# A change to a kernel

A Trainium2 kernel in raw Bass. Each change is traced through the code before it is run; then its result is given, and at the end why.

## The inputs

From the reference program:

~~~python
D_MODEL = 2048
BATCH = 1
SEQ = 256
DEPTH = 1
N_MIXERS = 4
HEAD_DIM = 128
N_HEADS = D_MODEL // HEAD_DIM
Q_BLOCK = 128
EPS = 1e-6
FOX_FGATE_BIAS = 2.0
MLA_Q_RANK = 512
MLA_KV_RANK = 512
MLA_NOPE = 128
MLA_ROPE = 64
MLA_V = 128
ROPE_THETA = 10000.0
SGU_CHUNK = 128
SGU_WIDTH = D_MODEL
SGU_GROUP_DIM = 128
SGU_GROUPS = SGU_WIDTH // SGU_GROUP_DIM
D_FF = 5632
CONV_WIDTH = 3
CHUNK = 64
HG_HEADS = 8
HG_DK = 128
HG_DV = 128
HG_WIDTH = HG_HEADS * HG_DV
AT_HEADS = 16
AT_DH = 64
AT_WIDTH = AT_HEADS * AT_DH
LEFT_CHUNKS = 8
BAND = (LEFT_CHUNKS + 1) * CHUNK
REL_CLIP = 256
N_REL = 2 * REL_CLIP + 1
D_FF_2 = 4 * D_MODEL
N_BRANCH = 2
D_IN = 4 * HG_WIDTH + 3 * AT_WIDTH + N_BRANCH * D_MODEL
SPLIT_POINTS = (HG_WIDTH, 2 * HG_WIDTH, 3 * HG_WIDTH, 4 * HG_WIDTH,
                4 * HG_WIDTH + AT_WIDTH, 4 * HG_WIDTH + 2 * AT_WIDTH, 4 * HG_WIDTH + 3 * AT_WIDTH)
_drawn_inputs = setup_inputs
def setup_inputs(seed=0):
    out = dict(first_inputs(seed))
    for name, value in second_inputs(seed + 1).items():
        if name != "x":
            out[name + "_2"] = value
    return out
def setup_inputs(seed=0):
    import zlib
    import numpy as np
    out = dict(_drawn_inputs(seed))
    spreads = {}
    factors = {'ffn_conv_b': 7.111,
     'hg_norm_w_2': 25.502,
     'rel_bias_2': 24.554,
     'norm_mix_w_2': 6.469,
     'norm_mlp_w_2': 16.437,
     'norm_final_w_2': 7.393}
    for name, (base, spread) in spreads.items():
        noise = np.random.default_rng([zlib.crc32(name.encode()), seed]).standard_normal(out[name].shape)
        drawn = base * np.exp(spread * noise) if base else spread * noise
        out[name] = __import__('jax').numpy.asarray(drawn.astype(out[name].dtype))
    for name, factor in factors.items():
        out[name] = (out[name] * factor).astype(out[name].dtype)
    return out
~~~

## The kernel

This version passes the check below. Parts that the changes do not touch are left out, as marked.

~~~python
from contextlib import ExitStack
import numpy as np
import concourse.bass as bass
from concourse import mybir
ALU = mybir.AluOpType
ACT = mybir.ActivationFunctionType
AX_X, AX_XY = mybir.AxisListType.X, mybir.AxisListType.XY
F32 = mybir.dt.float32
F32R = mybir.dt.float32r
U8 = mybir.dt.uint8
P = 128
T = 256
TT = T // P
D = 2048
KT = D // P
# ... lines 16 to 18 left out
JT = CW // P
RING = 4
AHEAD = RING - 1
SLOT_K = 2
SPC = KT // SLOT_K
NCH = D // CW
FOX_H = 16
GROUPS = FOX_H // JT
# ... lines 27 to 38 left out
G_MIX, G_FFN, G_MIX2, G_MLP2, G_FQ, G_FK, G_LB, G_END = 0, 16, 32, 48, 64, 65, 66, 82
# ... lines 40 to 68 left out
def build_program(nc, a, out):
    with ExitStack() as ctx:
# ... lines 71 to 77 left out
        A_hi, A_lo = sb("A_hi", [P, KT, T], F32R), sb("A_lo", [P, KT, T], F32R)
        B_hi, B_lo = sb("B_hi", [P, KT, T], F32R), sb("B_lo", [P, KT, T], F32R)
# ... lines 80 to 132 left out
        turned, turn_act, turn_dve = sem("turned"), sem("turn_act"), sem("turn_dve")
# ... lines 134 to 146 left out
        half_block, half_sent, half_back, half_scaled = (
            sem("half_block"), sem("half_sent"), sem("half_back"), sem("half_scaled"))
# ... lines 149 to 151 left out
        mixed_hi, mixed_lo = sem("mixed_hi"), sem("mixed_lo")
# ... lines 153 to 173 left out
        R7 = R6 + rounds(NCH * SPC)
        B7 = rounds(SPC + NCH * JT // SLOT_K)
        R_END = R7 + FFN2 * B7
        F1 = rounds(3 * SPC)
        U1 = rounds(2 * SPC)
        U2 = rounds(SPC)
        TN_X, TN_RES1, TN_VALUE, TN_DOWN1 = 0, 4, 8, 9
        TN_HG = TN_DOWN1 + 4
        TN_MERGE, TN_RES2, TN_FFN2 = TN_HG + 6, TN_HG + 10, TN_HG + 14
# ... lines 183 to 192 stand in the diff
                  + [4 * HG_W + k * AT_W + CW for k in range(3)] + GATE_COL[3:])
        HG_AT = [18, 54]
        AT_AT = [93, 137]
        def hg_step(p):
            for g, b in enumerate(HG_AT):
                if p == b:
                    return g, "turn_q", 0
                if p == b + 2:
                    return g, "turn_f", 0
# ... lines 202 to 208 left out
        def at_steps(p):
            steps = []
            for g, b in enumerate(AT_AT):
                for j in range(8):
                    for kind, at in (("mix", 2 * j + 5), ("turn_p", 2 * j + 3), ("score", 2 * j + 1)):
                        if p == b + at:
                            steps.append((kind, g, j))
                for j in range(0, 8, 2):
                    if p == b + 2 * j - 1:
# ... lines 218 to 224 stand in the diff
                    if p == begun[j] + after[kind]]
        stage_q, stage_k = unit(0), unit(1)
        v_sb, sq_sb = unit(2), unit(3)
        qT, kT = unit(4)[:, 0:T], unit(4)[:, T:2 * T]
        cum = unit(5)[0:FOX_H, 0:T]
        logf = unit(5)[:, 2 * T:2 * T + TT * FOX_H].rearrange("p (t c) -> p t c", t=TT)
        until = unit(5)[:, 3 * T:4 * T]
        fw_raw = unit(6)[:, 0:256]
        f_lin = unit(6)[0:2 * FOX_H, 320:320 + T]
        f_logit, f_abs = unit(6)[:, 256:288], unit(6)[:, 288:320]
        fw = C_hi[:, 0:2, :].rearrange("p j t -> p (j t)").rearrange("p (k n) -> p k n", k=KT)
        fw_hi, fw_lo = fw[:, :, 0:FOX_H], fw[:, :, FOX_H:2 * FOX_H]
        gates = scratch[:, 9:15, :].rearrange("p u c -> p (u c)").rearrange("p (h b c) -> p h b c", h=FOX_H, b=3)
        level_rows = unit(7)
        qk_rows = nc.dram_tensor("qk_rows", (2, P, 1024), F32, kind="Internal").ap()
        fox_x, fox_q, fox_k = unit(6), unit(8), unit(5)
        at_x, at_q, at_k = (unit(1), unit(0)), unit(13), unit(14)
        cum_rows = nc.dram_tensor("cum_rows", (FOX_H, 3, P), F32, kind="Internal").ap()
# ... lines 243 to 247 left out
        up_rows = nc.dram_tensor("up_rows", (P, 1024), F32, kind="Internal").ap()
        v_pad = scratch[:, 2:4, :].rearrange("p t (h d) -> p t h d", d=P)
        biased = scratch[:, 4:6, :].rearrange("p u c -> p (u c)").rearrange("p (h t) -> p h t", t=T)
        rel_rows = scratch[:, 11:13, :].rearrange("p u c -> p (u c)").rearrange("p (h t) -> p h t", t=T)
        q2T, k2T = unit(6)[:, 0:T], unit(6)[:, T:3 * T].rearrange("p (u t) -> p u t", u=2)
        h_q, h_k, run, rest = unit(4), unit(5), unit(6), unit(7)
        h_v, h_g = unit(8), unit(9)
        Z = [unit(10), unit(11)]
        near, far = unit(12), unit(13)[:, 0:CW]
# ... lines 257 to 262 stand in the diff
            return u.rearrange("p (b j t q) -> p t j b q", b=4, j=JT, t=TT)[:, t]
        def of_quads(u, j):
            return u.rearrange("p (a j t q) -> p j t a q", a=4, j=JT, t=TT)[:, j]
        def block_columns(u, t):
            return u.rearrange("p (b j t q) -> p t b j q", b=4, j=JT, t=TT)[:, t]
        def tokens(u):
            return u.rearrange("p (t a q) -> p t a q", t=TT, a=4)
        def from_quads(u):
            return u.rearrange("p (a m q) -> p m a q", a=4, m=JT * TT)
# ... lines 272 to 274 left out
        def _(sp):
# ... lines 276 to 304 left out
            for p, (c, k) in enumerate(OUT1):
# ... lines 306 to 352 left out
        def _(pe):
            def gemm(R, p, hi, lo, kp, banks, first, last, late=None, half=None):
                pe.wait_ge(w_lo_ready, RING * R + p + 1)
                ring = p % RING
                for t in range(TT):
                    if late and t == 1:
                        pe.wait_ge(*late)
                    for kk in range(SLOT_K):
# ... lines 361 to 365 left out
                        m = pe.matmul(o, lo[:, kt, ts], wh, start=False, stop=last and kk == SLOT_K - 1)
# ... lines 367 to 369 left out
            def turn(src, n):
                pe.wait_ge(turn_act, n)
                pe.wait_ge(turn_dve, n)
                for j in range(JT):
                    for t in range(TT):
                        m = pe.transpose(turn_ps[:, j * T + t * P:j * T + (t + 1) * P], src(t, j), ident)
                m.then_inc(turned, 1)
            def halves(u):
                return lambda t, j: u[:, t * CW + j * P:t * CW + (j + 1) * P]
            def chunk_of_resid(c):
                return lambda t, j: resid[:, t, c * CW + j * P:c * CW + (j + 1) * P]
            def turn_pair(j0, done):
                for j in (j0, j0 + 1):
                    for t in range(TT):
                        m = pe.transpose(acc[:, 4 + j, t * P:(t + 1) * P], chunk_of_resid(0)(t, j), ident)
# ... lines 385 to 391 left out
            def gemm_first():
                for kk in range(SLOT_K):
# ... lines 394 to 396 left out
                    for t in range(TT):
                        pe.matmul(acc[:, BK[0][t], :], A_hi[:, kk, t * P:(t + 1) * P], wh, start=kk == 0, stop=False)
                    pe.wait_ge((w0_lo, w_lo_ready)[kk], 1)
                    for t in range(TT):
                        pe.matmul(acc[:, BK[0][t], :], A_hi[:, kk, t * P:(t + 1) * P], wl, start=False, stop=False)
                    pe.wait_ge(early_lo, kk + 1)
                    for t in range(TT):
                        m = pe.matmul(acc[:, BK[0][t], :], A_lo[:, kk, t * P:(t + 1) * P], wh, start=False, stop=False)
# ... lines 405 to 411 left out
            def first_steps(p):
# ... lines 413 to 415 left out
                if p == 1:
                    pe.wait_ge(turn_dve, TN_X + 1)
                if p in (1, 2, 3):
                    pe.wait_ge(x_in[p], 16)
                    turn(chunk_of_resid(p), TN_X + p)
                if p in (2, 4):
                    pe.wait_ge(turn_dve, TN_X + 1 + p // 2)
                if p == 4:
                    turn_tabs()
                if p == 6:
                    pe.wait_ge(turn_dve, NCH)
                if p == 9:
                    pe.wait_ge(f_lo, 1)
                    pe.wait_ge(tabs_kept, 1)
                    o = acc[0:2 * FOX_H, 6, 0:T]
                    for kt in range(KT):
                        pe.matmul(o, fw[:, kt, :], A_hi[:, kt, :], start=kt == 0, stop=False)
                        m = pe.matmul(o, fw[:, kt, :], A_lo[:, kt, :], start=False, stop=kt == KT - 1)
                    m.then_inc(f_turned, 1)
                if p == 11:
                    pe.wait_ge(f_kept, 1)
                    for t in range(TT):
                        m = pe.transpose(acc[:, 6, T + 2 * t * FOX_H:T + 2 * (t + 1) * FOX_H],
                                         f_lin[:, t * P:(t + 1) * P], ident[0:2 * FOX_H, 0:2 * FOX_H])
# ... lines 440 to 442 left out
            def cumulate():
                pe.wait_ge(log_f, 1)
                pe.wait_ge(late_in, 16)
                pe.matmul(acc[0:FOX_H, 7, 0:T], logf[:, 0, :], until, start=True, stop=False)
                pe.matmul(acc[0:FOX_H, 7, P:T], logf[:, 1, :], until[:, 0:P], start=False, stop=True).then_inc(cum_turned, 1)
# ... lines 448 to 459 left out
            def fox_step(kind, g, j):
# ... lines 461 to 466 left out
                if kind == "mix":
                    pe.wait_ge(probs_kept, n + 1)
                    pe.wait_ge(mixed_lo, n)
                    pe.wait_ge(z1_out, 3 * g + 3)
                    v = halves(v_sb)
                    pe.matmul(acc[:, 5, 0:T], v(0, j), pT[:, 0:T], start=True, stop=False)
                    pe.matmul(acc[:, 5, P:T], v(1, j), pT[:, T:T + P], start=False, stop=True).then_inc(mixed, 1)
            def fox_pass(R, g, first=False):
                for p in range(3 * SPC):
# ... lines 476 to 490 left out
                    gemm(R, p, A_hi, A_lo, s, BK[c % 2], s == 0, s == SPC - 1, late, z1_half if s == SPC - 1 else None)
# ... lines 492 to 495 left out
            for p, (c, k) in enumerate(OUT1):
                for kind, j in fox_steps(p, last=True):
                    fox_step(kind, GROUPS - 1, j)
                late = None
                if k == 0:
                    if c == 0:
                        pe.wait_ge(z1_first, 3 * GROUPS)
                        late = z1_out, 3 * GROUPS
                    elif c > 1:
# ... lines 505 to 512 stand in the diff
                    c, s = divmod(p, SPC)
# ... lines 514 to 525 stand in the diff
            def downs(R, p0, banks, free, ready, steps=None, operand=(C_hi, C_lo)):
                for q in range(2 * NCH):
                    n, s = divmod(q, 2)
                    if steps:
                        steps(q)
                    if q == 0:
                        pe.wait_ge(*ready)
                    if s == 0 and free[n]:
                        pe.wait_ge(*free[n])
# ... lines 535 to 539 left out
            def last_value(q):
                if q == 2:
                    pe.wait_ge(up1_out, 2 * FFN1)
                    turn(halves(up_q), TN_VALUE)
            def down1_steps(q):
                if q >= 3 and q % 2 == 1:
                    m = (q - 3) // 2
                    pe.wait_ge(down1_out, 4 * (FFN1 - 1) + m + 1)
                    turn(chunk_of_resid(m), TN_DOWN1 + m)
# ... lines 549 to 551 left out
            downs(R4 - 2, 0, D1_LAST, [None, (down1_out, 4 * (FFN1 - 1) - 1), (down1_out, 4 * (FFN1 - 1) + 1), (down1_out, 4 * (FFN1 - 1))], (gated, FFN1),
                  down1_steps, (B_hi, B_lo))
            def level(g, k):
# ... lines 555 to 559 left out
                elif k == 0:
                    pe.wait_ge(turn_dve, TN_HG + 3 * g + 2)
# ... lines 562 to 575 left out
            def hg_mix(g):
                pe.wait_ge(lv_kept, (LEVELS + 1) * (g + 1))
                pe.wait_ge(z2_out, 4 * g + 3)
                v = halves(h_v)
# ... lines 580 to 587 left out
            def at_step(kind, g, j):
                n = FOX_H + 8 * g + j
                pair = FOX_H + 4 * g + j // 2
                if kind == "score":
                    if n == FOX_H:
                        pe.wait_ge(turn_dve, TN_HG + 6)
# ... lines 594 to 598 left out
                if kind == "mix":
                    pe.wait_ge(probs_kept, n + 1)
                    pe.wait_ge(z2_out, 8 + 6 * g + 3)
                    if j % 2 == 0:
                        pe.wait_ge(mixed_lo, pair)
# ... lines 604 to 611 left out
            for p in range(Z2 * SPC):
                c, s = divmod(p, SPC)
                if p == 1:
                    pe.wait_ge(down1_out, 4 * FFN1)
                    turn(chunk_of_resid(3), TN_DOWN1 + 3)
                step = hg_step(p)
                if step:
                    g, kind, k = step
                    if kind in ("turn_q", "turn_f"):
                        f = kind == "turn_f"
                        pe.wait_ge(z2_out, 4 * g + 1 + f)
                        turn(halves(stage_k if f else stage_q), TN_HG + 3 * g + f)
# ... lines 624 to 627 left out
                    if kind == "turn_y":
                        pe.wait_ge(hg_normed, g + 1)
                        turn(halves(Z[0]), TN_HG + 3 * g + 2)
# ... lines 631 to 634 left out
                if p in (0, 2, 4, 6):
                    pe.wait_ge(turn_dve, TN_DOWN1 + p // 2 + 1)
                if s == 0 and c >= 2:
                    pe.wait_ge(z2_out, c - 1)
                gemm(R4, p, A_hi, A_lo, s, BK[c % 2], s == 0, s == SPC - 1)
            H = SPC // 2
            for p in range(NCH * SPC):
                n, s = divmod(p, SPC)
                if p == 0:
                    pe.wait_ge(z2_out, Z2 - 1)
                    pe.wait_ge(turn_dve, TN_HG + 6)
                if p == H:
                    pe.wait_ge(z2_out, Z2)
                    pe.wait_ge(mixed_lo, FOX_H + AT_H // 2)
                if s % H == 0 and n:
                    pe.wait_ge(merge_read, 2 * n - 1 + s // H)
                gemm(R5, p, B_hi, B_lo, s, BK[s // H], s % H == 0, s % H == H - 1)
            for p in range(NCH * SPC):
# ... lines 653 to 663 stand in the diff
                    else:
                        pe.wait_ge(res2_out, n - 1)
                gemm(R6, p, A_hi, A_lo, s, BK[n % 2], s == 0, s == SPC - 1)
            def ups2(R, i, first=False):
                for p in range(SPC):
# ... lines 669 to 680 stand in the diff
            ups2(R7, 0, first=True)
            def downs2(R, p0, i, operand, banks=D2_BANKS):
                downs(R, p0, banks, [None, None, None, (down2_out, 4 * i - 3)], (up2_lo, i), None, operand)
            ups2(R7 + U2, 1)
            downs2(R7 + U2, SPC, 1, (C_hi, C_lo))
            pe.wait_ge(down2_out, 3)
            with pe.Fori(2, FFN2) as i:
                R = R7 + U2 + B7 * (i - 1)
                ups2(R, i)
                downs2(R, SPC, i, (C_hi, C_lo))
                pe.wait_ge(down2_out, 4 * i - 1)
            def last_downs():
                H = NCH
                pe.wait_ge(up2_lo, FFN2)
                for q in range(H):
                    gemm(R_END - 2, q, A_hi, A_lo, q % 2, D2_LAST[q // 2], q % 2 == 0, q % 2 == 1)
                pe.wait_ge(down2_out, 4 * FFN2 - 3)
                for t in range(TT):
                    for q in range(H, 2 * NCH):
# ... lines 700 to 702 left out
                        for kk in range(SLOT_K):
                            wh, wl = (w[:, q % RING, kk * CW:(kk + 1) * CW] for w in (w_hi, w_lo))
                            kt, last = q % 2 * SLOT_K + kk, q % 2 == 1 and kk == SLOT_K - 1
                            pe.matmul(o, A_hi[:, kt, ts], wh, start=q % 2 == 0 and kk == 0, stop=False)
                            pe.matmul(o, A_hi[:, kt, ts], wl, start=False, stop=False)
                            m = pe.matmul(o, A_lo[:, kt, ts], wh, start=False, stop=last)
# ... lines 709 to 712 left out
        def _(act):
# ... lines 714 to 750 left out
            def operand_back(n, src, hi, kt, g=None):
                nth = BY_BLOCK.index(n)
                act.wait_ge(half_back, 64 * (nth + 1))
                if g is not None:
                    for j in range(JT):
                        v = src.rearrange("p (a j e) -> p j a e", a=4, j=JT)[:, j]
                        m = act.activation(v, v, ACT.Copy, scale=gain[:, g + kt + j:g + kt + j + 1])
                    chain.link(m)
                act.activation(in_tokens(hi[:, kt:kt + JT, :]), from_quads(src), ACT.Copy).then_inc(turn_act, 1)
# ... lines 760 to 770 left out
            def keep_mix(n, nth, dst):
# ... lines 772 to 777 left out
            def early_operand(j):
                return act.activation(A_hi[:, j, :], acc[:, 4 + j, 0:T], ACT.Copy,
# ... lines 780 to 796 left out
            operand(TN_X + 1, A_hi, JT, G_MIX)
# ... lines 798 to 803 left out
            def first_steps(p):
                if p in (0, 1):
                    operand(TN_X + 2 + p, A_hi, (2 + p) * JT, G_MIX)
# ... lines 807 to 810 left out
                if p == 2:
                    act.dma_start(f_bias, a["b_f"].partition_broadcast(P)).then_inc(f_in, 16)
                    act.dma_start(fw_raw.rearrange("p (k n) -> p k n", k=KT),
                                  a["w1"][:, 3 * D:3 * D + FOX_H].rearrange("(k p) n -> p k n", p=P)).then_inc(f_in, 16)
# ... lines 815 to 823 left out
                if p == 9:
                    act.wait_ge(f_turned, 1)
                    act.activation(f_lin, acc[0:2 * FOX_H, 6, 0:T], ACT.Copy).then_inc(f_kept, 1)
# ... lines 827 to 848 left out
            def fox_step(kind, g, j):
# ... lines 850 to 860 left out
                if kind == "mix":
                    keep_mix(n, n, B_hi[:, bass.ds(n, 1), :])
            def fox_pass(R, g, first=False):
                for p in range(3 * SPC):
# ... lines 865 to 873 left out
                    if s == SPC - 1:
                        if not first:
                            act.wait_ge(*((mixed, JT * g) if c == 2 else (qk_block, 2 * g - 1 + c)))
                        evacuate((stage_q, stage_k, v_sb)[c], BK[c % 2], rstd, RING * R + p + 1, z1_out,
# ... lines 878 to 880 left out
            fox_pass(R1 + F1, 1)
            with act.Fori(2, GROUPS) as g:
                fox_pass(R1 + F1 * g, g)
            for p in range(NCH * SPC):
                split(R2, p)
                for kind, j in fox_steps(p, last=True):
                    fox_step(kind, GROUPS - 1, j)
                for m in range(NCH - 1):
# ... lines 889 to 895 stand in the diff
                if not first:
                    act.wait_ge(conv_dve, n)
                act.activation(up_f.rearrange("p (m a q) -> p m a q", m=JT * TT, a=4), from_quads(up_t),
                               ACT.Copy).then_inc(up1_flat, 1)
            def conv_tap(i, half, src, dst, done):
                for j in range(JT):
                    col = JT * i + j + half * (D_FF // P)
                    m = act.activation(dst[:, j * T:(j + 1) * T], src[:, j * T:(j + 1) * T], ACT.Identity,
# ... lines 904 to 923 left out
                        act.wait_ge(gated, i)
                    conv_tap(i, 1, up_f, u_T, conv_act)
                if k == 5:
                    act.wait_ge(slot_done, RING * R)
                    gated_value(i)
            def gated_value(i, hi=C_hi):
                act.wait_ge(product, i + 1)
                act.activation(hi[:, 0:JT, :].rearrange("p k t -> p (k t)"), u_T, ACT.Copy).then_inc(gated_hi, 1)
# ... lines 932 to 937 stand in the diff
                        act.wait_ge(rstd_ready, 2)
                    if at and 1 <= p <= 6:
                        gate_step(p - 1, 0)
                    if not first and at <= p <= at + 5:
                        value_step(p - at, i - 1, R)
                    if last and p >= 2 * SPC - 2:
                        gate_step(p - 2 * SPC + 2, i)
                    if p % SPC == SPC - 1:
# ... lines 946 to 948 left out
                        if last and c:
# ... lines 950 to 967 left out
            ups1(R4 - 2 - B3, FFN1 - 1, last=True)
            for q in range(2 * NCH):
# ... lines 970 to 975 left out
                if q == 5:
                    gated_value(FFN1 - 1, B_hi)
            for q in range(2 * NCH):
                split(R4 - 2, q)
                if q >= 3 and q % 2 == 1:
                    m = (q - 3) // 2
                    operand(TN_DOWN1 + m, A_hi, m * JT, G_MIX2)
                    square(2, m)
            def keep_z2(c):
                after = RING * R4 + SPC * (c + 1)
                banks = BK[c % 2]
                if c < 8:
# ... lines 988 to 996 left out
                    evacuate((stage_q, stage_k, h_v, h_g)[k], banks, rstd, after, z2_out)
                    if k == 3:
                        act.wait_ge(turn_dve, TN_HG + 3 * g + 2)
                        act.wait_ge(z2_out, c + 1)
                        act.activation(unit(14), h_g, ACT.Sigmoid).then_inc(hg_sig, 1)
                elif 8 <= c < 11 or 14 <= c < 17:
# ... lines 1003 to 1005 left out
                    if k < 2:
                        act.wait_ge(*((qk_block, 2 * GROUPS + 1 + k) if g else (turned, on_pe(TN_HG + 5))))
                        evacuate((stage_q, stage_k)[k], banks, rstd, after, z2_out, blocks=True)
                    else:
                        act.wait_ge(slot_done, after)
                        act.wait_ge(*((mixed, FOX_H + 8) if g else (zeroed, 1)))
# ... lines 1012 to 1017 left out
                else:
# ... lines 1019 to 1023 left out
                    if c == 21:
                        act.wait_ge(masked, FOX_H + AT_H)
                    evacuate(unit(GATE_U[c - 11 if c < 14 else c - 14]), banks, rstd, after, z2_out)
            def at_step(kind, g, j):
                n = FOX_H + 8 * g + j
                pair = FOX_H + 4 * g + j // 2
# ... lines 1030 to 1042 left out
                if kind == "mix" and j % 2 == 1:
                    keep_mix(n, pair, B_hi[:, pair - 8:pair - 7, :])
            for p in range(Z2 * SPC):
                split(R4, p)
                if p == 1:
                    operand(TN_DOWN1 + 3, A_hi, 3 * JT, G_MIX2)
# ... lines 1049 to 1051 left out
                if step:
                    g, kind, k = step
                    if kind in ("turn_q", "turn_f"):
                        f = kind == "turn_f"
                        act.wait_ge(turned, on_pe(TN_HG + 3 * g + f + 1))
                        act.wait_ge(turn_dve, TN_HG + 3 * g + f)
# ... lines 1058 to 1062 left out
                        act.wait_ge(hg_mixed, g + 1)
                        act.wait_ge(hg_gated, g + 1)
                        act.activation(unit(14), pair3, ACT.Square, scale=P ** -0.5).then_inc(hg_square, 1)
                    if kind == "turn_y":
                        operand(TN_HG + 3 * g + 2, B_hi, g * JT)
                for kind, g, j in at_steps(p):
                    at_step(kind, g, j)
                if p % SPC == SPC - 1:
                    keep_z2(p // SPC)
# ... lines 1072 to 1078 stand in the diff
                    for k in range(2):
                        u = unit(GATE_U[n + NCH * k])
                        m = act.activation(u, u, ACT.Sigmoid)
                    m.then_inc(gate2_sig, 1)
# ... lines 1083 to 1094 stand in the diff
                act.activation(in_tokens(hi[:, 0:JT, :]), from_quads(block_t), ACT.Copy).then_inc(up2_hi, 1)
# ... lines 1096 to 1101 stand in the diff
                        act.wait_ge(rstd_ready, 4)
                    if not first and p == at:
                        act.wait_ge(slot_done, RING * R)
                        up2_operand(i - 1, C_hi)
                if not first:
                    act.wait_ge(up2_block, i)
                act.wait_ge(slot_done, RING * R + SPC)
                for t in range(TT):
                    m = act.activation(by_block(block_q, t), acc[:, BK[3 if first else 0][t], :].rearrange("p (j b q) -> p j b q", j=JT, b=4),
# ... lines 1111 to 1122 left out
            for q in range(2 * NCH):
                split(R_END - 4, q)
                if q == 6:
                    up2_operand(FFN2 - 1, A_hi)
# ... lines 1127 to 1154 left out
        def _(dve):
# ... lines 1156 to 1162 left out
            def operand(n, hi, lo, kt, g=None):
# ... lines 1164 to 1172 left out
                m.then_inc(turn_dve, 1)
            def operand_back(n, src, hi, lo, kt):
                dve.wait_ge(turn_act, n + 1)
                dve.tensor_tensor(in_tokens(lo[:, kt:kt + JT, :]), from_quads(src), f32(in_tokens(hi[:, kt:kt + JT, :])),
                                  ALU.subtract).then_inc(turn_dve, 1)
            def half_blocks(n, x, src, ready):
                nth = BY_BLOCK.index(n)
                dve.wait_ge(*ready)
                if nth:
                    dve.wait_ge(half_sent, 16 * nth)
# ... lines 1183 to 1185 left out
            def chunk_of_resid(c):
                return lambda t: resid[:, t, c * CW:(c + 1) * CW]
# ... lines 1188 to 1214 left out
            def keep_mix(nth, hi, lo):
                dve.wait_ge(mixed_hi, nth + 1)
                dve.tensor_tensor(lo, acc[:, 5, 0:T].unsqueeze(1), f32(hi), ALU.subtract).then_inc(mixed_lo, 1)
            def early_operand(j):
                dve.wait_ge(*((early_hi, j + 1) if j < 3 else (turn_act, 1)))
                return dve.scalar_tensor_tensor(
                    out=A_lo[:, j, :], in0=acc[:, 4 + j, 0:T], scalar=gain[:, G_MIX + j:G_MIX + j + 1],
                    in1=f32(A_hi[:, j, :]), op0=ALU.mult, op1=ALU.subtract)
# ... lines 1223 to 1231 left out
            early_operand(3).then_inc(turn_dve, 1)
            split(0, 1 - AHEAD)
            split(0, 2 - AHEAD)
            operand(TN_X + 1, A_hi, A_lo, JT, G_MIX)
            def first_steps(p):
                if p in (0, 1):
                    operand(TN_X + 2 + p, A_hi, A_lo, (2 + p) * JT, G_MIX)
# ... lines 1239 to 1256 left out
                if p == 11:
# ... lines 1258 to 1260 left out
                    for half in range(2):
                        for t in range(TT):
                            v = f_logit[:, t * FOX_H:(t + 1) * FOX_H]
                            col = T + (2 * t + half) * FOX_H
                            m = dve.scalar_tensor_tensor(out=v, in0=acc[:, 6, col:col + FOX_H], scalar=rstd[:, t:t + 1],
# ... lines 1266 to 1274 left out
                if p == 2 * SPC:
                    dve.wait_ge(const_in, 16)
                    dve.wait_ge(cum_turned, 1)
                    dve.tensor_copy(cum, acc[0:FOX_H, 7, 0:T]).then_inc(cum_kept, 1)
            def blocked_heads(u):
                return u.rearrange("p (b m q) -> p b m q", b=4, m=2 * JT)
            def head_squares(u, nth):
                dve.wait_ge(z1_out, nth)
# ... lines 1283 to 1286 left out
            def head_norm(u, nth):
                dve.wait_ge(head_rstd, nth)
# ... lines 1289 to 1291 left out
            def qk_blocks(x, u, nth):
# ... lines 1293 to 1298 left out
            def fox_step(kind, g, j):
# ... lines 1300 to 1302 left out
                if kind == "mix":
                    keep_mix(n, B_hi[:, bass.ds(n, 1), :], B_lo[:, bass.ds(n, 1), :])
            def fox_pass(R, g, first=False):
                for p in range(3 * SPC):
# ... lines 1307 to 1317 left out
                    if p == SPC + 3:
                        head_squares(stage_q, 3 * g + 1)
                    if p == SPC + 5:
                        head_norm(stage_q, 2 * g + 1)
# ... lines 1322 to 1324 left out
                        qk_blocks(fox_x, stage_q, 2 * g + 1)
# ... lines 1326 to 1329 left out
                        dve.wait_ge(head_normed, 2 * g + 2)
                        dve.wait_ge(qk_sent, 32 * g + 16)
                        qk_blocks(fox_x, stage_k, 2 * g + 2)
            fox_pass(R1, 0, first=True)
            fox_pass(R1 + F1, 1)
            for g in range(2, GROUPS):
                fox_pass(R1 + F1 * g, g)
            for p in range(NCH * SPC):
                split(R2, p)
# ... lines 1339 to 1347 stand in the diff
                        add_chunk(m, BK[m % 2], RING * R2 + p + 1, res1_out)
            def turn_blocks(n, first=False):
                dve.wait_ge(up1_out, n + 1)
                if not first:
                    dve.wait_ge(up1_sent, 16 * n)
                dve.transpose(up_x, up_q).then_inc(up1_block, 1)
            def conv_taps(i, half, d, src, dst):
                for j in range(JT):
                    col = JT * i + j + half * (D_FF // P)
# ... lines 1357 to 1377 left out
                    dve.wait_ge(conv_dve, 2 * i + 2)
                    dve.tensor_tensor(u_T, u_T, g_T, ALU.mult).then_inc(product, 1)
                if k == 5:
                    gated_low(i, C_hi, C_lo)
            def gated_low(i, hi, lo):
                dve.wait_ge(gated_hi, i + 1)
                dve.tensor_tensor(flat(lo[:, 0:JT, :]), u_T, f32(flat(hi[:, 0:JT, :])), ALU.subtract).then_inc(gated, 1)
            def ups1(R, i, first=False, at=0, last=False):
                for p in range(2 * SPC):
# ... lines 1387 to 1392 stand in the diff
                    if at and 1 <= p <= 6:
                        gate_step(p - 1, 0)
                    if not first and at <= p <= at + 5:
                        value_step(p - at, i - 1)
                    if p == SPC:
                        turn_blocks(2 * i, first)
                if first:
                    turn_blocks(1)
            def downs(R, p0, banks, done, ahead=True, steps=None, turn=None):
                for q in range(2 * NCH):
                    if ahead or q + AHEAD < 2 * NCH:
                        split(R, p0 + q)
                    if turn is not None and q == 0:
                        turn_blocks(turn)
# ... lines 1407 to 1411 left out
            def last_steps(q):
                gate_step(q + 3, FFN1 - 1)
                if q == 3:
                    dve.wait_ge(turn_act, TN_VALUE + 1)
                    chain.link(conv_taps(FFN1 - 1, 1, 1, turn_ps, u_T))
                    conv_taps(FFN1 - 1, 1, 2, turn_ps, u_T).then_inc(turn_dve, 1)
                if q == 4:
                    dve.wait_ge(turn_dve, TN_VALUE + 1)
                    dve.tensor_tensor(u_T, u_T, g_T, ALU.mult).then_inc(product, 1)
                if q == 5:
                    gated_low(FFN1 - 1, B_hi, B_lo)
            ups1(R3 + U1, 1, at=7)
            downs(R3 + U1, 2 * SPC, D1_BANKS, down1_out, steps=lambda q: gate_step(q - 1, 1), turn=3)
            with dve.Fori(2, FFN1 - 1) as i:
# ... lines 1426 to 1428 left out
                downs(R, 2 * SPC, D1_BANKS, down1_out, steps=lambda q: gate_step(q - 1, i), turn=2 * i + 1)
                chain.leave(FFN1 - 3)
            ups1(R4 - 2 - B3, FFN1 - 1, last=True)
            downs(R4 - 4, 0, D1_TURN, down1_out, steps=last_steps)
            def down1_steps(q):
                if q >= 3 and q % 2 == 1:
                    m = (q - 3) // 2
                    operand(TN_DOWN1 + m, A_hi, A_lo, m * JT, G_MIX2)
# ... lines 1437 to 1466 left out
            for p in range(Z2 * SPC):
                split(R4, p)
                if p == 1:
                    operand(TN_DOWN1 + 3, A_hi, A_lo, 3 * JT, G_MIX2)
# ... lines 1471 to 1475 left out
                if step:
                    g, kind, k = step
                    if kind == "turn_q":
# ... lines 1479 to 1481 left out
                        dve.scalar_tensor_tensor(out=h_q, in0=turn_ps, scalar=float(P) ** -0.5, in1=unit(14),
                                                 op0=ALU.mult, op1=ALU.mult).then_inc(turn_dve, 1)
                    if kind == "turn_f":
# ... lines 1485 to 1491 left out
                        dve.tensor_scalar(h_k, run, -1.0, 1.0, ALU.mult, ALU.add).then_inc(turn_dve, 1)
# ... lines 1493 to 1502 left out
                for g, b in enumerate(HG_AT):
# ... lines 1504 to 1509 left out
                    if p == b + 34:
                        operand(TN_HG + 3 * g + 2, B_hi, B_lo, g * JT)
# ... lines 1512 to 1524 left out
                for g, c in enumerate((8, 14)):
                    for k in range(2):
                        if p == SPC * (c + k + 1) + 1:
                            nth = 2 * (GROUPS + g) + k
                            dve.wait_ge(z2_out, c + k + 1)
                            qk_blocks(at_x[k], (stage_q, stage_k)[k], nth + 1)
                for kind, g, j in at_steps(p):
                    if kind == "score":
                        mask_scores(FOX_H + 8 * g + j, j % 2, lambda t: biased[:, j, (1 - t) * P:2 * P])
                    if kind == "mix" and j % 2 == 1:
                        k = 8 + 4 * g + j // 2
                        keep_mix(8 + k, B_hi[:, k:k + 1, :], B_lo[:, k:k + 1, :])
            H = SPC // 2
            for p in range(NCH * SPC):
                split(R5, p)
# ... lines 1540 to 1546 stand in the diff
                    dve.wait_ge(gate2_sig, n + 1)
                    dve.wait_ge(slot_done, RING * R5 + p + 1)
                    if k == 0 and n:
                        dve.wait_ge(half_block, BY_BLOCK.index(TN_MERGE + n - 1) + 1)
                    g3 = unit(GATE_U[n + NCH * k]).rearrange("p (t c) -> p t c", t=TT)
                    dve.tensor_tensor((stage_q, stage_k)[k].rearrange("p (t c) -> p t c", t=TT), g3,
                                      acc[:, 2 * k:2 * k + 2, :], ALU.mult).then_inc(merge_read, 1)
                    if k == 1:
                        dve.wait_ge(merge_read, 2 * n + 2)
                        dve.tensor_tensor(stage_q, stage_q, stage_k, ALU.add).then_inc(merged_out, 1)
# ... lines 1557 to 1567 stand in the diff
            def up2_operand(i, hi, lo):
                dve.wait_ge(up2_hi, i + 1)
                dve.tensor_tensor(in_tokens(lo[:, 0:JT, :]), from_quads(block_t), f32(in_tokens(hi[:, 0:JT, :])),
                                  ALU.subtract).then_inc(up2_lo, 1)
# ... lines 1572 to 1577 stand in the diff
                    if not first and p == at:
                        up2_operand(i - 1, C_hi, C_lo)
                dve.wait_ge(up2_out, i + 1)
                dve.tensor_tensor(block_q, block_q, block_q, ALU.mult).then_inc(up2_squared, 1)
                dve.wait_ge(up2_squared, i + 1)
                dve.wait_ge(*((half_sent, 16 * len(BY_BLOCK)) if first else (up2_sent, 16 * i)))
                dve.transpose(block_x, block_q).then_inc(up2_block, 1)
            ups2(R7, 0, first=True)
            ups2(R7 + U2, 1, at=6)
# ... lines 1587 to 1592 left out
            downs(R_END - 4, 0, D2_BANKS, down2_out,
                  steps=lambda q: q == 6 and up2_operand(FFN2 - 1, A_hi, A_lo))
# ... lines 1595 to 1634 left out
        def _(pool):
# ... lines 1636 to 1647 left out
            def head_norm(nth):
                pool.wait_ge(head_sums, nth + 1)
                if nth:
                    pool.wait_ge(head_normed, nth)
                inverse_root(head_rs, head_ss, 2 * JT, head_rstd)
            qk_by_quad = qk_rows.rearrange("k (a p) (b e) -> k b p a e", a=4, b=4)
            def send_blocks(nth, x):
                pool.wait_ge(qk_block, nth + 1)
                if nth > 1:
                    pool.wait_ge(qk_back, 64 * (nth - 1))
                pool.dma_start(qk_rows[nth % 2], x).then_inc(qk_sent, 16)
            def bring_blocks(nth, kept, dst):
                pool.wait_ge(qk_sent, 16 * (nth + 1))
                if kept:
                    pool.wait_ge(qk_kept, kept)
                for b in range(4):
                    pool.dma_start(dst[32 * b:32 * (b + 1), :].rearrange("p (a e) -> p a e", a=4),
                                   qk_by_quad[nth % 2, b]).then_inc(qk_back, 16)
            norm(0)
            for g in range(GROUPS):
                for k in range(2):
                    head_norm(2 * g + k)
                    send_blocks(2 * g + k, fox_x)
                    if g == 0 and k == 1:
                        pool.wait_ge(level_in, 16)
                        pool.tensor_copy(levels[:, :, :].rearrange("p l t -> p (l t)"), level_rows).then_inc(levels_made, 1)
# ... lines 1674 to 1691 stand in the diff
            pool.wait_ge(masked, FOX_H)
            pool.memset(near, 0.0).then_inc(filled, 1)
            up_by_quad = up_rows.rearrange("(a p) (b e) -> b p a e", a=4, b=4)
            for n in range(2 * FFN1 - 1):
                pool.wait_ge(up1_block, n + 1)
                if n:
                    pool.wait_ge(up1_back, 64 * n)
                pool.dma_start(up_rows, up_x).then_inc(up1_sent, 16)
                pool.wait_ge(up1_sent, 16 * (n + 1))
# ... lines 1701 to 1728 left out
            load_bias(1)
            for k in range(2):
                send_blocks(2 * GROUPS + 2 + k, at_x[k])
                bring_blocks(2 * GROUPS + 2 + k, FOX_H + AT_H // 4, (at_q, at_k)[k])
            for n in range(NCH - 1):
                half_trip(TN_MERGE + n, block_x, block_t,
                          (turn_dve, TN_MERGE + n) if n else (mixed, FOX_H + AT_H))
            pool.wait_ge(merged_out, NCH)
            pool.dma_start(gain_out, a["gain_out"].partition_broadcast(P)).then_inc(gain_in, 16)
# ... lines 1738 to 1744 stand in the diff
                    pool.wait_ge(up2_back, 64 * i)
                else:
                    pool.wait_ge(half_back, 64 * len(BY_BLOCK))
                pool.dma_start(turn_rows, block_x).then_inc(up2_sent, 16)
                pool.wait_ge(up2_sent, 16 * (i + 1))
                pool.wait_ge(*((up2_lo, i) if i else (turn_dve, TN_RES2 + 3)))
                for b in range(4):
                    pool.dma_start(block_t[32 * b:32 * (b + 1), :].rearrange("p (a e) -> p a e", a=4),
                                   rows_by_quad[b]).then_inc(up2_back, 16)
# ... lines 1754 to 1756 left out
def kernel(**inputs):
# ... lines 1758 to 1778 left out
    for name, v in arrays.items():
        v = np.ascontiguousarray(v)
        fed[f"in_{name}"] = v
        aps[name] = nc.dram_tensor(f"in_{name}", v.shape, mybir.dt.from_np(v.dtype), kind="ExternalInput").ap()
    out = nc.dram_tensor("out_h", (1, T, D), F32, kind="ExternalOutput").ap()
# ... lines 1784 to 1786 left out
~~~

## The check

Each version is built for the chip and then run in the instruction-level simulator with its race detector on. The run must end, and the outputs must be finite and agree with the reference within bounds. A version can fail by a data race, a semaphore race, a deadlock, NaN or inf, wrong values, a read of memory that it has not written, or a refusal by the build. The simulator fills memory that was never written with NaN and refuses most reads of bytes that still belong to an earlier tile.

## Change 1, to the kernel above

~~~diff
--- before.py
+++ after.py
@@ -183,10 +183,10 @@
         BY_BLOCK = [TN_RES1 + m for m in range(3)] + [TN_MERGE + n for n in range(3)] + [TN_RES2 + n for n in range(3)]
         def on_pe(n):
             return n - sum(m < n for m in BY_BLOCK)
-        OUT1 = ([(0, k) for k in range(6)] + [(1, k) for k in range(6)] + [(0, 6), (0, 7), (1, 6), (1, 7)]
+        OUT1 = ([(0, k) for k in range(6)] + [(1, k) for k in range(6)] + [(0, 6), (1, 6), (0, 7), (1, 7)]
                 + [(c, k) for c in (2, 3) for k in range(8)])
-        OUT1_END = [14, 16, 24, 32]
-        RES1_AT = [20, 23, 30]
+        OUT1_END = [15, 16, 24, 32]
+        RES1_X, RES1_AT = [15, 18, 24], [21, 25]
         GATE_COL = [4 * HG_W + 3 * AT_W + k * CW for k in range(8)]
         Z2_COL = ([k * HG_W + g * CW for g in range(2) for k in range(4)]
                   + [4 * HG_W + k * AT_W for k in range(3)] + GATE_COL[:3]
@@ -218,7 +218,7 @@
                         steps.append(("turn_qk", g, j))
             return steps
         def fox_steps(p, last=False):
-            begun = (2, 4, 5, 7) if last else (3, 5, 7, 9)
+            begun = (2, 4, 6, 8) if last else (3, 5, 7, 9)
             after = {"mix": 4, "turn_p": 2, "score": 0, "turn_qk": -1} if last else \
                     {"mix": 5, "turn_p": 2, "score": 0, "turn_qk": -2}
             return [(kind, j) for kind in ("mix", "turn_p", "score", "turn_qk") for j in range(JT)
@@ -257,6 +257,7 @@
         GATE_U = [8, 9, 10, 11, 12, 13, 14, 4]
         block_q, block_x, block_t = unit(0), unit(2), unit(3)
         turn_rows = nc.dram_tensor("turn_rows", (P, 1024), F32, kind="Internal").ap()
+        half_rows = nc.dram_tensor("half_rows", (P, 1024), F32, kind="Internal").ap()
         res1_x, res1_t = unit(6), (unit(5), unit(8), unit(5))
         gain_out = scratch[:, 4:6, :].rearrange("p u c -> p (u c)")
         def by_block(u, t):
@@ -505,8 +506,8 @@
                         pe.wait_ge(res1_out, c - 1)
                 if p == 0:
                     pe.wait_ge(mixed_lo, FOX_H - JT)
-                if p == 12:
-                    pe.wait_ge(mixed_lo, FOX_H)
+                if p in (12, 14):
+                    pe.wait_ge(mixed_lo, FOX_H - (14 - p))
                 gemm(R2, p, B_hi, B_lo, k, BK[c % 2], k == 0, k == SPC - 1, late)
             def ups1(R, i, first=False):
                 for p in range(2 * SPC):
@@ -514,12 +515,11 @@
                     if first:
                         if p == 0:
                             pe.wait_ge(res1_out, 3)
-                            pe.wait_ge(turn_dve, TN_RES1 + 3)
                         if p == 2:
                             pe.wait_ge(res1_out, 4)
-                            turn(chunk_of_resid(3), TN_RES1 + 3)
-                        if p == 6:
-                            pe.wait_ge(turn_dve, TN_RES1 + 4)
+                            turn(chunk_of_resid(3), TN_RES1)
+                        if p in (0, 2, 4, 6):
+                            pe.wait_ge(turn_dve, TN_RES1 + p // 2 + 1)
                     elif p % SPC == 0:
                         pe.wait_ge(up1_out, 2 * i - 1 + p // SPC)
                     gemm(R, p, A_hi, A_lo, s, BK[c], s == 0, s == SPC - 1)
@@ -653,11 +653,9 @@
                 n, s = divmod(p, SPC)
                 if p == 2:
                     pe.wait_ge(merged_out, NCH)
-                    turn(halves(stage_q), TN_MERGE + NCH - 1)
-                if p == 0:
-                    pe.wait_ge(turn_dve, TN_MERGE + 3)
-                if p == 6:
-                    pe.wait_ge(turn_dve, TN_MERGE + 4)
+                    turn(halves(stage_q), TN_MERGE)
+                if p in (0, 2, 4, 6):
+                    pe.wait_ge(turn_dve, TN_MERGE + p // 2 + 1)
                 if s == 0:
                     if n < 2:
                         pe.wait_ge(merge_read, 2 * NCH - 1 + n)
@@ -669,12 +667,11 @@
                     if first:
                         if p == 0:
                             pe.wait_ge(res2_out, 3)
-                            pe.wait_ge(turn_dve, TN_RES2 + 3)
                         if p == 2:
                             pe.wait_ge(res2_out, 4)
-                            turn(chunk_of_resid(3), TN_RES2 + 3)
-                        if p == 6:
-                            pe.wait_ge(turn_dve, TN_RES2 + 4)
+                            turn(chunk_of_resid(3), TN_RES2)
+                        if p in (0, 2, 4, 6):
+                            pe.wait_ge(turn_dve, TN_RES2 + p // 2 + 1)
                     elif p == 0 and not isinstance(i, int):
                         pe.wait_ge(up2_out, i)
                     gemm(R, p, B_hi, B_lo, p, BK[3 if first else 0], p == 0, p == SPC - 1)
@@ -889,7 +886,7 @@
                     if p == OUT1_END[m] + 2:
                         act.wait_ge(res1_out, m + 1)
                         square(1, m)
-                    if p == RES1_AT[m]:
+                    if m < 2 and p == RES1_AT[m]:
                         operand_back(TN_RES1 + m, res1_t[m], A_hi, m * JT, G_FFN)
             def flatten(n, first=False):
                 act.wait_ge(up1_back, 64 * (n + 1))
@@ -932,6 +929,8 @@
             def ups1(R, i, first=False, at=0, last=False):
                 for p in range(2 * SPC):
                     split(R, p)
+                    if first and p == 1:
+                        operand_back(TN_RES1 + 2, res1_t[2], A_hi, 2 * JT, G_FFN)
                     if first and p == 2:
                         operand(TN_RES1 + 3, A_hi, 3 * JT, G_FFN)
                         square(1, 3)
@@ -1072,7 +1071,7 @@
             for p in range(NCH * SPC):
                 split(R5, p)
                 n, s = divmod(p, SPC)
-                if n and s == 6:
+                if n and s == 7:
                     operand_back(TN_MERGE + n - 1, block_t, A_hi, (n - 1) * JT)
                 if s == 0:
                     act.wait_ge(z2_out, Z2)
@@ -1083,12 +1082,14 @@
             for p in range(NCH * SPC):
                 split(R6, p)
                 n, s = divmod(p, SPC)
+                if p == 1:
+                    operand_back(TN_MERGE + 2, block_t, A_hi, 2 * JT)
                 if p == 2:
                     operand(TN_MERGE + NCH - 1, A_hi, (NCH - 1) * JT)
                 if p == 2 + SPC * n and n:
                     act.wait_ge(res2_out, n)
                     square(3, n - 1)
-                if n and s == 6:
+                if n and s == 7:
                     operand_back(TN_RES2 + n - 1, block_t, B_hi, (n - 1) * JT, G_MLP2)
             def up2_operand(i, hi):
                 act.wait_ge(up2_back, 64 * (i + 1))
@@ -1096,6 +1097,8 @@
             def ups2(R, i, first=False, at=2):
                 for p in range(SPC):
                     split(R, p)
+                    if first and p == 1:
+                        operand_back(TN_RES2 + 2, block_t, B_hi, 2 * JT, G_MLP2)
                     if first and p == 2:
                         operand(TN_RES2 + 3, B_hi, 3 * JT, G_MLP2)
                         square(3, 3)
@@ -1339,9 +1342,9 @@
                 for kind, j in fox_steps(p, last=True):
                     fox_step(kind, GROUPS - 1, j)
                 for m in range(NCH - 1):
-                    if p == OUT1_END[m]:
+                    if p == RES1_X[m]:
                         half_blocks(TN_RES1 + m, res1_x, chunk_of_resid(m), (res1_out, m + 1))
-                    if p == RES1_AT[m]:
+                    if m < 2 and p == RES1_AT[m]:
                         operand_back(TN_RES1 + m, res1_t[m], A_hi, A_lo, m * JT)
                 for m in range(NCH):
                     if p == OUT1_END[m] - 1:
@@ -1387,6 +1390,8 @@
                     split(R, p)
                     if last and p == 2 * SPC - 1:
                         gate_step(2, i)
+                    if first and p == 1:
+                        operand_back(TN_RES1 + 2, res1_t[2], A_hi, A_lo, 2 * JT)
                     if first and p == 2:
                         operand(TN_RES1 + 3, A_hi, A_lo, 3 * JT, G_FFN)
                         sum_squares(1)
@@ -1540,7 +1545,7 @@
                 n, s = divmod(p, SPC)
                 if n and s == 0:
                     half_blocks(TN_MERGE + n - 1, block_x, lambda t: stage_q[:, t * CW:(t + 1) * CW], (merged_out, n))
-                if n and s == 6:
+                if n and s == 7:
                     operand_back(TN_MERGE + n - 1, block_t, A_hi, A_lo, (n - 1) * JT)
                 if s % H == H - 1:
                     k = s // H
@@ -1557,11 +1562,13 @@
             for p in range(NCH * SPC):
                 split(R6, p)
                 n, s = divmod(p, SPC)
+                if p == 1:
+                    operand_back(TN_MERGE + 2, block_t, A_hi, A_lo, 2 * JT)
                 if p == 2:
                     operand(TN_MERGE + NCH - 1, A_hi, A_lo, (NCH - 1) * JT)
                 if n and s == 0:
                     half_blocks(TN_RES2 + n - 1, block_x, chunk_of_resid(n - 1), (res2_out, n))
-                if n and s == 6:
+                if n and s == 7:
                     operand_back(TN_RES2 + n - 1, block_t, B_hi, B_lo, (n - 1) * JT)
                 if s == SPC - 1:
                     add_chunk(n, BK[n % 2], RING * R6 + p + 1, res2_out)
@@ -1572,6 +1579,8 @@
             def ups2(R, i, first=False, at=2):
                 for p in range(SPC):
                     split(R, p)
+                    if first and p == 1:
+                        operand_back(TN_RES2 + 2, block_t, B_hi, B_lo, 2 * JT)
                     if first and p == 2:
                         operand(TN_RES2 + 3, B_hi, B_lo, 3 * JT, G_MLP2)
                         sum_squares(3)
@@ -1674,18 +1683,18 @@
                     if g == 0 and k == 1:
                         pool.wait_ge(cum_out, 32)
                     bring_blocks(2 * g + k, JT * g, (fox_q, fox_k)[k])
-            half_by_quad = turn_rows.rearrange("(a p) (b e) -> b p a e", a=4, b=4)
+            rows_by_quad, half_by_quad = (r.rearrange("(a p) (b e) -> b p a e", a=4, b=4) for r in (turn_rows, half_rows))
             def half_trip(n, x, dst, free):
                 nth = BY_BLOCK.index(n)
                 pool.wait_ge(half_block, nth + 1)
-                if nth:
-                    pool.wait_ge(half_back, 64 * nth)
-                pool.dma_start(turn_rows, x).then_inc(half_sent, 16)
+                if nth > 1:
+                    pool.wait_ge(half_back, 64 * (nth - 1))
+                pool.dma_start((half_rows, turn_rows)[nth % 2], x).then_inc(half_sent, 16)
                 pool.wait_ge(half_sent, 16 * (nth + 1))
                 pool.wait_ge(*free)
                 for b in range(4):
                     pool.dma_start(dst[32 * b:32 * (b + 1), :].rearrange("p (a e) -> p a e", a=4),
-                                   half_by_quad[b]).then_inc(half_back, 16)
+                                   (half_by_quad, rows_by_quad)[nth % 2][b]).then_inc(half_back, 16)
             for m in range(NCH - 1):
                 half_trip(TN_RES1 + m, res1_x, res1_t[m], (turn_dve, TN_RES1 + m - 1) if m == 2 else (qk_kept, FOX_H))
             norm(1)
@@ -1738,7 +1747,6 @@
             for n in range(NCH - 1):
                 half_trip(TN_RES2 + n, block_x, block_t, (turn_dve, TN_RES2 + n - 1 if n else TN_MERGE + 3))
             norm(3)
-            rows_by_quad = half_by_quad
             for i in range(FFN2):
                 pool.wait_ge(up2_block, i + 1)
                 if i:
~~~

### Trace

1. Hunks in order.
   - `OUT1`, `OUT1_END`, `RES1_X`/`RES1_AT`: step order of R2, and when residual chunks go out and return.
   - `fox_steps`: `begun` becomes (2, 4, 6, 8).
   - `half_rows`: a new DRAM tensor, same shape as `turn_rows`.
   - PE, R2: waits on `mixed_lo` at p = 12 and 14.
   - PE, `ups1`, R6, `ups2`: `turn(..., TN_RES1 / TN_MERGE / TN_RES2)`, and `turn_dve` waits at p = 0, 2, 4, 6.
   - ACT and DVE, RES1: `m < 2` guard, third `operand_back` moved to `ups1` p == 1.
   - ACT and DVE, R5 and R6: s == 6 becomes s == 7; `operand_back` of chunk 2 added at R6 p == 1 and `ups2` p == 1.
   - Pool: `half_trip` alternates `half_rows` and `turn_rows` with a looser `half_back` wait; `rows_by_quad` moves up.

2. `OUT1`. Index 12 is (0,6), 13 is (1,6), 14 is (0,7), 15 is (1,7). Chunk 0 ends at 14 and chunk 1 at 15, so `OUT1_END` 15, 16 fits `p == OUT1_END[m] - 1`. With SLOT_K = 2, k = 6 reads kt 12, 13 and k = 7 reads kt 14, 15. At p = 12 the wait is `FOX_H - 2` = 14 (heads 0 to 13), at p = 14 it is 16. Mix steps fall at begun + 4 = 6, 8, 10, 12. The mix at p = 12 is issued by PE before that step's gemm, so the 16 demanded at p = 14 has its producer ahead of it. Order and coverage agree.

3. RES1 sends. DVE runs `half_blocks` at p = 15, 18, 24, after `res1_out` 1, 2, 3 from p = 14, 15, 23. `operand_back` runs at 21 and 25, and at R3 p = 1 for m = 2. The guard `if m < 2 and p == RES1_AT[m]` makes each chunk run once; `RES1_AT` has two entries and the guard stops index 2. PE at R3 p = 0 needs `TN_RES1 + 1`, at p = 2 needs +2, both from R2. At p = 4 it needs +3, from DVE p = 1, which depends on PE only through earlier steps. No cycle shows here.

4. The relabelled `turn`. `turn(src, n)` waits `turn_act` and `turn_dve` >= n. With n = `TN_RES1` = 4, transposes 0 to 3 have been consumed; the three returned blocks take no PE transpose. Likewise `TN_MERGE` = `TN_HG + 6` covers `TN_HG + 5`, and `TN_RES2` = `TN_MERGE + 4` covers `TN_MERGE + 3`. The previous PE transpose is consumed in each case, provided the counters advance once per label.

5. `half_trip`. Trips 0 and 1 go to different DRAM rows. Trip 2 reuses `half_rows` after `half_back` >= 64. Could trip 1's returns help meet trip 0's 64? Trip 1's `free` is `(qk_kept, FOX_H)`, which does not imply trip 0's return, and the old `64 * nth` wait that did is gone. The Trainium skill's DMA page warns that two DMAs in flight sharing one semaphore can fill each other's count. ACT's wait for 64 at p = 21 may therefore be weak. The existing `send_blocks` has a like `64 * (nth - 1)` wait with two returns possible, though the consumers that would settle that comparison are left out. This stays a possible C finding, dependent on how Pool-queue completions are modelled.

6. R5 repeats. T = 256 and D = 2048; `TN_MERGE, TN_RES2` differ by 4 and `RES1_X` serves three of four chunks, so NCH = 4, and SPC = 16 // 2 = 8. The loop `for p in range(NCH * SPC)` has p = 0..31, n = 0..3. `if n and s == 7: operand_back(TN_MERGE + n - 1, ...)` fires at p = 15 (n = 1, chunk 0), p = 23 (chunk 1) and p = 31 (n = 3, chunk 2). R6 then adds `if p == 1: operand_back(TN_MERGE + 2, block_t, A_hi, 2 * JT)`. Does a guard exclude n = 3 in R5? None does, unlike the `m < 2` of RES1. Chunk 2 runs twice on both ACT and DVE.

7. Counters after that. The p = 31 call takes `turn_act` and `turn_dve` to `TN_MERGE + 3`. The repeat at R6 p = 1 takes them to `TN_MERGE + 4`, before `operand(TN_MERGE + NCH - 1, ...)` runs.

8. Accesses in the repeat. ACT waits `half_back` >= 64 * 6, already met, and rewrites `A_hi[:, 8:12, :]`. DVE waits `turn_act` >= `TN_MERGE + 3`, met by the first run, so its subtraction may read `A_hi[:, 8:12]` while ACT rewrites it: nothing orders the pair.
   PE at R6 p = 4 reads `A_hi` and `A_lo` kt 8, 9 after `turn_dve` >= `TN_MERGE + 3`, also already met. Its other wait, `w_lo_ready`, comes from the split for step 4. `split(0, 1 - AHEAD)` in the prologue shows splits run AHEAD = 3 early, so that is `split(R6, 1)`, placed before the repeat on both engines. Hence PE's read is not ordered behind the second write either. The engines are independent and only semaphores order them, as the Trainium skill's architecture page states.

9. Chunk 3. PE's p = 6 wait for `TN_MERGE + 4` can be met by DVE's repeated increment rather than by the `operand` that writes kt 12 to 15, so that wait no longer proves its data.

10. R6 and `ups2`. `if n and s == 7` gives `TN_RES2 + 0, 1, 2` at p = 15, 23, 31, and `ups2` `first and p == 1` runs `TN_RES2 + 2` again. Here `g` is set: ACT does `act.activation(v, v, ACT.Copy, scale=gain[...])` in place on `block_t`, then writes `B_hi`. The repeat multiplies by `gain[G_MLP2]` a second time, and `norm_mlp_w_2` is scaled by 16.437. Where the second pass lands before PE's read, chunk 2 is wrong in value; PE's waits for `TN_RES2 + 3` are already met, so this too is unordered.

11. Deadlock check. The repeats add increments, and waits that are already met or met by their own increments; every wait is `wait_ge`, so extra counts cannot block one. `rows_by_quad` is defined before its use in the last Pool loop; `half_rows` and `turn_rows` are each written by a send before they are read back.

12. Ranking. The duplicated `operand_back` is certain from the printed loop bounds, and from the R6 repeat on, ACT's rewrite of `A_hi[:, 8:12]` is unordered with DVE's and PE's reads. The wrong gain comes later. The shared `half_back` count is earlier in the run but depends on the model of Pool-queue completion. The forecast is a data race.

Verdict before the run: it fails with a data race (chance of passing: 4 in 100).

### Result

The version failed with a data race.

~~~text
RaceCondition: Single-core race (core 0)
WRITE(A_hi) without proper synchronization with prior op READ(A_hi) which is DVE instruction #1389, but this WRITE is only synchronized with DVE instructions through #1386.
Prior Instruction I-13283 : DVE TensorTensor wait:S[turn_act]>=22 out=[dt.float32r@A_lo_set+2048:[[4096, 128], [1, 1024]]] in=[dt.float32@scratch_set+3072:[[15360, 128], [32, 8], [256, 4], [1, 32]], dt.float32@A_hi_set+2048:[[4096, 128], [1, 1024]]] op=AluOpType.subtract  update:S[turn_dve]++1
Current Instruction I-10813 : ACT Activation wait:S[half_back]>=384 out=[dt.float32r@A_hi_set+2048:[[4096, 128], [1, 1024]]] in=[dt.float32@scratch_set+3072:[[15360, 128], [32, 8], [256, 4], [1, 32]], 0, 1, 0] func=ActivationFunctionType.Copy  update:S[turn_act]++1
~~~

## Trying a fix

Steps 6 to 8 found it: `half_back`>=384 is 64 * 6, `turn_act`>=22 is `TN_MERGE + 3`, offset 2048 is kt 8. The repair excludes n = 3 in R5 and, per step 10, R6; for step 5's mixed `half_back` counts, returns wait for earlier returns.

~~~diff
--- before.py
+++ after.py
@@ -1072,5 +1072,5 @@
                 split(R5, p)
                 n, s = divmod(p, SPC)
-                if n and s == 7:
+                if 0 < n < NCH - 1 and s == 7:
                     operand_back(TN_MERGE + n - 1, block_t, A_hi, (n - 1) * JT)
                 if s == 0:
@@ -1090,5 +1090,5 @@
                     act.wait_ge(res2_out, n)
                     square(3, n - 1)
-                if n and s == 7:
+                if 0 < n < NCH - 1 and s == 7:
                     operand_back(TN_RES2 + n - 1, block_t, B_hi, (n - 1) * JT, G_MLP2)
             def up2_operand(i, hi):
@@ -1546,5 +1546,5 @@
                 if n and s == 0:
                     half_blocks(TN_MERGE + n - 1, block_x, lambda t: stage_q[:, t * CW:(t + 1) * CW], (merged_out, n))
-                if n and s == 7:
+                if 0 < n < NCH - 1 and s == 7:
                     operand_back(TN_MERGE + n - 1, block_t, A_hi, A_lo, (n - 1) * JT)
                 if s % H == H - 1:
@@ -1569,5 +1569,5 @@
                 if n and s == 0:
                     half_blocks(TN_RES2 + n - 1, block_x, chunk_of_resid(n - 1), (res2_out, n))
-                if n and s == 7:
+                if 0 < n < NCH - 1 and s == 7:
                     operand_back(TN_RES2 + n - 1, block_t, B_hi, B_lo, (n - 1) * JT)
                 if s == SPC - 1:
@@ -1692,4 +1692,6 @@
                 pool.dma_start((half_rows, turn_rows)[nth % 2], x).then_inc(half_sent, 16)
                 pool.wait_ge(half_sent, 16 * (nth + 1))
+                if nth:
+                    pool.wait_ge(half_back, 64 * nth)
                 pool.wait_ge(*free)
                 for b in range(4):
~~~

Each label now advances `turn_act` and `turn_dve` once, so `TN_MERGE + 3` and `TN_RES2 + 3` prove chunk 2 and the gain is applied once. The new Pool wait counts only returns already issued, so it adds no cycle, and sends still run ahead of earlier returns. The remaining risk is a later reuse of `block_t` or `unit(5)` in left-out lines, or a hazard that this race hid. A pass is likely. Chance of passing: 85 in 100.

The patched version passed the check.

The run confirms that the patched version passes the check; it was not run on a chip. The four guards cure the fault and keep the later returns. The Pool wait holds one trip's returns behind the previous trip's; for trips 4, 5 and 6 the `free` wait on `turn_dve` gives that order already. From trip 3 on `half_block` gives it too, since DVE runs the previous trip's `operand_back` before `half_blocks`. No run shows its need.

## Why change 1 failed

A call moved past a loop's end must lose its last trip inside the loop. Otherwise two runs of it write the same bytes with every counted wait already met. ACT and DVE have their own streams and meet only at semaphores (Trainium skill, architecture page). Before the change, the `s == 6` call was the only one for each chunk, so there was no second write.

On a chip the reported rewrite alone likely stores the same values, as no gain is applied there. The same repeat for `TN_RES2 + 2` would give wrong values by the code (not run).

The trace in hindsight. Step 6 decided it, and steps 7 and 8 gave the counts that the message prints. PE's unordered read in step 8 leans on `split`, whose body is left out.

Step 10's second fault, the double gain, is absent from the patched version. Step 5's doubt has a rule: an increment that a wait did not count is safe when it is ordered after that wait or after the increments that the wait counted. In change 1 Pool waits for trip 1's send, which it issues after trip 0's returns, before it issues trip 1's returns, so the doubt was not shown to be a real hazard. With the patch's Pool wait, each trip's returns come after the previous trip's, so the second holds. The failing run named no fault there, which settles nothing for the chip.

To carry over. When a call in an unrolled loop is moved past the loop's end, list every trip on which the old guard still fires and count the calls per chunk. Counted `wait_ge` waits will let a duplicate through early rather than stop it.
